# A change to a kernel

A Trainium2 kernel in raw Bass. Each change is traced through the code before it is run; then its result is given, and at the end why.

## The inputs

From the reference program:

~~~python
D_MODEL = 1024
BATCH = 1
SEQ = 512
DEPTH = 1
CHUNK = 64
LEFT_CHUNKS = 8
BAND = (LEFT_CHUNKS + 1) * CHUNK
Q_BLOCK = 128
MLA_HEADS = 8
MLA_Q_RANK = 256
MLA_KV_RANK = 128
MLA_NOPE = 64
MLA_ROPE = 32
MLA_QK = MLA_NOPE + MLA_ROPE
MLA_V = 64
ROPE_THETA = 10000.0
CA_HEADS = 8
CA_HEAD_DIM = 64
REL_CLIP = 128
D_MIX = MLA_HEADS * MLA_V + CA_HEADS * CA_HEAD_DIM
D_IN = MLA_Q_RANK + MLA_KV_RANK + MLA_ROPE + 3 * CA_HEADS * CA_HEAD_DIM
D_FF = 2816
CONV_WIDTH = 3
N_MOD = 6
EPS = 1e-6
NEG_INF = -1e30
PLE_DIM = 256
HEAD_DIM = 64
D_MIX_2 = D_MODEL
SB_HEADS = D_MIX_2 // 2 // HEAD_DIM
RET_HEADS = D_MIX_2 // 2 // HEAD_DIM
SB_WIDTH = SB_HEADS * HEAD_DIM
RET_WIDTH = RET_HEADS * HEAD_DIM
D_IN_2 = 3 * SB_WIDTH + 4 * RET_WIDTH
RET_CHUNK = 128
ROPE_BASE = 10000.0
N_EXPERTS = 32
TOP_K = 4
D_EXPERT = D_MODEL
SWIGLU_LIMIT = 7.0
SWIGLU_ALPHA = 1.702
MOE_BLOCK = 128
_drawn_inputs = setup_inputs
def setup_inputs(seed=0):
    out = dict(first_inputs(seed))
    for name, value in second_inputs(seed + 1).items():
        if name != "x":
            out[name + "_2"] = value
    return out
def setup_inputs(seed=0):
    import zlib
    import numpy as np
    out = dict(_drawn_inputs(seed))
    spreads = {}
    factors = {'g_q_latent': 5.261,
     'g_mla_q': 4.086,
     'g_mla_k': 5.913,
     'g_ca_q': 3.649,
     'g_ca_k': 4.397,
     'sb_q_gain_2': 4.136,
     'sb_k_gain_2': 4.453,
     'ret_q_gain_2': 3.098,
     'ret_k_gain_2': 3.193,
     'ret_gn_gain_2': 3.277,
     'ret_gn_bias_2': 8.282,
     'b_up_gate_2': 7.199,
     'b_down_2': 8.0,
     'g_ple_norm_2': 200.0,
     'b_router_2': 3.619}
    for name, (base, spread) in spreads.items():
        noise = np.random.default_rng([zlib.crc32(name.encode()), seed]).standard_normal(out[name].shape)
        drawn = base * np.exp(spread * noise) if base else spread * noise
        out[name] = __import__('jax').numpy.asarray(drawn.astype(out[name].dtype))
    for name, factor in factors.items():
        out[name] = (out[name] * factor).astype(out[name].dtype)
    return out
~~~

## The kernel

This version passes the check below. Parts that the changes do not touch are left out, as marked.

~~~python
import numpy as np
import concourse.bass as bass
from concourse import mybir
FP = mybir.dt.float32
BF = mybir.dt.bfloat16
FR = mybir.dt.float32r
I32 = mybir.dt.int32
U32 = mybir.dt.uint32
ALU = mybir.AluOpType
ACT = mybir.ActivationFunctionType
AX = mybir.AxisListType.X
P = 128
S = 512
NT = S // P
D = 1024
KT = D // P
# ... lines 17 to 26 left out
NE = 32
MAXSLOT = 50
TRASH = S
CW = 512
# ... lines 31 to 34 left out
SPLIT = list(range(HALVES))
# ... lines 36 to 70 left out
    at = 0
# ... lines 72 to 79 left out
def program(nc, g, out):
    where, packs, _ = constants()
    BASE = 16512
    KB = 1024
    names = [0]
    def at(off, shape, dt=FP, name=None):
        names[0] += 1
        return nc.alloc_sbuf_tensor_at(f"{name or 't'}_{names[0]}", shape, dt, offset=BASE + int(off))
    ring = [at(s * 16 * KB, [P, CHUNK], name=f"ring{s}") for s in range(RING_D)]
    x = at(64 * KB, [P, NT, D], name="x")
# ... lines 90 to 92 left out
    gate_a = at(96 * KB, [P, D], name="gate_a")
    gate_m = at(100 * KB, [P, D], name="gate_m")
# ... lines 95 to 115 left out
    R = 112 * KB
# ... lines 117 to 130 left out
    junk = at(R + 66 * KB, [P, D], name="junk")
    xn = [at(R + 70 * KB, [P, D], name="xn0"), at(R + 74 * KB, [P, D], name="xn1")]
    xn_mlp = [at(R + 8 * KB, [P, D], name="xn_mlp0"), at(R + 12 * KB, [P, D], name="xn_mlp1")]
# ... lines 134 to 160 left out
    gbias = at(R, [P, 2, D], name="gbias")
# ... lines 162 to 202 left out
    grow_f = at(R + 56 * KB, [P, D], name="grow_f")
    pp = at(R + 32 * KB, [P, NT, D], name="pp")
    bsum = at(R, [NE, 2 * D], name="bsum")
    brem = at(R + 12 * KB, [NE, 2 * D], name="brem")
    btmp = at(R + 66 * KB, [NE, D], name="btmp")
    tmpx = at(R + 54 * KB, [P, CW], name="tmpx")
    zero = at(R + 62 * KB, [P, D], name="zero")
    HALF = CHUNK // 2
    stage_at = [32 * KB, 40 * KB, 48 * KB, 56 * KB, 0, 8 * KB, 16 * KB, 24 * KB, 64 * KB, 72 * KB, 80 * KB, 88 * KB]
    stage = [at(o, [P, HALF], name=f"stage{i}") for i, o in enumerate(stage_at)]
    w_lo = [at(o, [P, HALF], FR, name=f"w_lo{i}") for i, o in enumerate(stage_at)]
    w_hi = [at(R + 8 * i * KB, [P, HALF], FR, name=f"w_hi{i}") for i in range(TOPS)]
    gate_hi = [at((32 + 8 * i) * KB, [P, HALF], FR, name=f"gate_hi{i}") for i in range(4)]
    rows = at(R + 48 * KB, [P, D], name="rows")
    xeT = [at(R + 52 * KB, [P, KT, P], FR, name="xeT_hi"), at(R + 91 * KB + 512, [P, KT, P], FR, name="xeT_lo")]
    ea = at(R + 56 * KB, [P, D], name="ea")
    eaT = [at(R + 60 * KB, [P, KT, P], FR, name="eaT_hi"), at(R + 76 * KB, [P, KT, P], FR, name="eaT_lo")]
    ey = at(R + 64 * KB, [P, D], name="ey")
    el = [at(R + (72 + 2 * i) * KB, [P, CW], name=f"el{i}") for i in range(2)]
    pick = at(R + 80 * KB, [P, NT, P], BF, name="pick")
# ... lines 223 to 229 stand in the diff
    def cc(n):
        return conc[:, where[n][0]:where[n][0] + where[n][1]]
    T = [96 * KB]
    def take_T(shape, dt=FP, name=None):
        t = at(T[0], shape, dt, name)
        T[0] += -(-int(np.prod(shape[1:])) * (2 if dt == BF else 4) // 32) * 32
        return t
    logits = take_T([P, NT, NE], name="logits")
    top8 = take_T([P, NT, 8], name="top8")
    topi = take_T([P, NT, 8], U32, name="topi")
    topf = take_T([P, NT, 8], name="topf")
    gate4 = take_T([P, NT, 4], name="gate4")
    chosen = take_T([P, NT, NE], BF, name="chosen")
    gate_of = take_T([P, NT, NE], name="gate_of")
    rank = take_T([P, NT, NE], name="rank")
    eqk = take_T([P, NT, NE], name="eqk")
    nblk = take_T([P, 4, NE], name="nblk")
    ends = take_T([P, NE], name="ends")
    slot_f = take_T([P, 3, MAXSLOT], name="slot_f")
# ... lines 249 to 267 left out
    xo = [at(R + (48 + 4 * i) * KB, [P, D], name=f"xo{i}") for i in range(2)]
    fgate = [at(R + (56 + 4 * i) * KB, [P, D], name=f"fgate{i}") for i in range(2)]
    hn_d = nc.dram_tensor("hn_rows", [S + P, D], FP).ap()
    acc_d = nc.dram_tensor("moe_sum", [S + P, D], FP).ap()
    pp_d = nc.dram_tensor("ple_rows", [S, D], FP).ap()
# ... lines 273 to 312 left out
    chunk(("ple",), (0, 2, D, cols(w["w_ple_proj_2"], 0, D)))
# ... lines 314 to 326 left out
    before = [max((j for j in range(i) if place[j] == place[i]), default=None) for i in range(ND)]
# ... lines 328 to 360 left out
    def product(label, b=None):
        if b is None:
            b = rot[0] % 8
            rot[0] += 1
        order.append((label, b))
# ... lines 366 to 443 left out
        product(("rO", n), 2 + n % 2)
        if n < NT - 1:
            product(("rkv", n), 4)
        if n:
            product(("oT", 3, n - 1), 7)
    product(("oT", 3, NT - 1), 7)
    for n in range(2):
        for t in range(NT):
            product(("wout2", n, t))
    for t in range(NT):
        product(("pT", t))
    for t in range(NT):
        for n in range(2):
            product(("ple", t, n))
        for j in range(2):
            product(("xT", 3, t, j))
    product(("router",))
    product(("rank",))
    product(("rows0",), 5)
# ... lines 463 to 469 stand in the diff
    for label, b in order:
        assert label not in bank_of, label
        uses[b] += 1
        told[b] += label[0] != "O"
        bank_of[label] = (b, uses[b], told[b])
    FU, TK = list(told), list(uses)
    late, late_uses = [], [0] * 8
    for t in range(NT):
        for n in range(2):
            late.append((("add", t, n), (2 * t + n) % 8))
    for t in range(NT):
        for j in range(2):
            late.append((("xT", 4, t, j), (2 * t + j) % 8))
    for t in range(NT):
        for n in range(2):
            late.append((("gate", t, n), (2 * t + n) % 8))
    for label, b in late:
        late_uses[b] += 1
        bank_of[label] = (b, late_uses[b], late_uses[b])
# ... lines 489 to 523 left out
    s_zero, s_zd, s_acc = sem("zeros"), sem("zeros_out"), sem("moe_sum_init")
    s_hn = [sem(f"hn_rows_out{i}") for i in range(2)]
    s_route, s_slots, s_b3 = sem("choices_gates_parts"), sem("slot_table"), sem("expert_bias_split")
    s_pick, s_idx, s_got, s_hotu = (sem(n) for n in (
# ... lines 528 to 531 left out
    s_bdn = sem("down_bias_in")
# ... lines 533 to 555 left out
    def full(eng, label):
        b, n, m = bank_of[label]
        eng.wait_ge((late_full if label in late else bank_full)[b], m)
        return bank[b]
# ... lines 560 to 562 left out
    def take(ins, label):
        ins.then_inc((late_taken if label in late else bank_taken)[bank_of[label][0]], 1)
# ... lines 565 to 602 left out
    def top_before(i, h):
        n = SPLIT.index(h)
        if isinstance(i, int):
            left = [(j, k) for j in range(i + 1) for k in SPLIT if (k < 8 or j) and (j, k) < (i, h) and top_of(k) == top_of(h)]
            return left[-1] if left else None
# ... lines 608 to 612 left out
    with nc.Block() as block:
        @block.sync
        def _(sp):
# ... lines 616 to 661 left out
            for n, c in enumerate((2, 5)):
                src = v["b_ada"][0, c * D:(c + 1) * D]
                sp.dma_start(gbias[:, n, :], row_bcast(src, D)).then_inc(s_gb, 16)
# ... lines 665 to 678 left out
            sp.dma_start(grow_f[:, :], row_bcast(v["g_ffn_norm_2"][0, :], D)).then_inc(s_grf, 16)
            sp.dma_start(wrt[:, :, :], w["w_router_2"].rearrange("(k p) n -> p k n", p=P)).then_inc(s_wrt, 16)
            sp.dma_start(brt[:, :], row_bcast(v["b_router_2"][0, :], NE)).then_inc(s_wrt, 16)
            sp.dma_start(ptok[:, :, :], v["p_2"][0, 0].rearrange("(t p) n -> p t n", p=P)).then_inc(s_ptok, 16)
            sp.dma_start(conc[:, :], v["consts"][:, packs["c"][0]:packs["c"][0] + packs["c"][1]]).then_inc(s_conc, 16)
            sp.dma_start(bsum[:, :], v["b_up_gate_2"][0]).then_inc(s_bsum, 16)
            def expert(h, e, down):
                k0 = h % 2 * (D // 2)
                if down:
                    c = h // 2 % 2
                    src = v["w_down_2"][0, bass.ds(e, 1), k0:k0 + D // 2, c * CW:(c + 1) * CW]
                else:
                    c = UP_ORDER[h // 2]
                    src = v["w_up_gate_2"][0, bass.ds(e, 1), k0:k0 + D // 2, c * CW:(c + 1) * CW]
                src = src.rearrange("e (k p) n -> p (e k) n", p=P)
                sp.dma_start(stage[h][:, :].rearrange("p (k n) -> p k n", k=KT // 2), src).then_inc(stage_in[h], 16)
            full(sp, ("wout2", 1, NT - 1))
            for h in range(8):
                if h % 2 == 0:
                    slot = (2, 3, 0, 1)[h // 2]
                    used(max(i for i in range(ND) if place[i] == slot))
                expert(h, 0, False)
# ... lines 701 to 715 stand in the diff
                half_done(sp, nb - 1, h)
                expert(h, d, True)
            for j in range(4):
                h = GATES_AT + j
                half_done(sp, nb - 1, h)
                src = cols(w["w_ple_gate_2"], j // 2 * CW, CW, j % 2 * (KT // 2), KT // 2)
                sp.dma_start(stage[h][:, :].rearrange("p (k n) -> p k n", k=KT // 2), src).then_inc(stage_in[h], 16)
            half_done(sp, nb - 1, 11)
            sp.dma_start(pp[:, :, :], pp_d.rearrange("(t p) n -> p t n", p=P)).then_inc(s_ppb, 16)
            for t in range(NT):
                sp.wait_ge(s_out, t + 1)
                sp.dma_start(out[0, t * P:(t + 1) * P, :], xo[t % 2][:, :]).then_inc(s_stored[t % 2], 16)
            for parity in range(2):
                sp.wait_ge(s_stored[parity], 16 * NT // 2)
        @block.gpsimd
        def _(pool):
            link = Chain(pool, chain_g)
            v = g
            pool.dma_start(posi[:, 0, :].unsqueeze(2), v["positions"].rearrange("a (t p) -> p t a", p=P), allow_slow_non_contiguous=True).then_inc(s_pos, 16)
            pool.dma_start(posi[:, 1, :].unsqueeze(2), v["positions_2"].rearrange("a (t p) -> p t a", p=P), allow_slow_non_contiguous=True).then_inc(s_pos, 16)
# ... lines 736 to 760 left out
            for t in range(NT):
                pool.wait_ge(s_xr, 3 * NT + t + 1)
                pool.dma_start(acc_d[t * P:(t + 1) * P, :], x[:, t, :]).then_inc(s_acc, 16)
            for t in range(NT):
                taken(pool, ("ple", t, 1))
                pool.dma_start(pp_d[t * P:(t + 1) * P, :], pp[:, t, :]).then_inc(s_pp, 16)
                pool.wait_ge(s_xn, 3 * NT + t + 1)
                pool.dma_start(hn_d[t * P:(t + 1) * P, :], xn[t % 2][:, :]).then_inc(s_hn[t % 2], 16)
            pool.wait_ge(s_zd, 16)
            pool.wait_ge(s_scat, 16)
            for parity in range(2):
                pool.wait_ge(s_hn[parity], 16 * NT // 2)
            pool.wait_ge(s_acc, 16 * NT)
            def gather():
                pool.indirect_dma_start(out=rows[:, :], out_offset=None, in_=hn_d[:, :],
                                        in_offset=bass.IndirectOffsetOnAxis(ap=idx_in[:, 0:1], axis=0)).then_inc(s_got, 16)
            def scatter():
                pool.indirect_dma_start(out=acc_d[:, :], out_offset=bass.IndirectOffsetOnAxis(ap=idx_out[:, 0:1], axis=0),
                                        in_=ey[:, :], in_offset=None, compute_op=ALU.add).then_inc(s_scat, 16)
            def output_stands(i):
                pool.wait_ge(bank_taken[4], TK[4] + 1 + i)
                pool.wait_ge(bank_taken[5], TK[5] + 1 + i)
                pool.wait_ge(s_ix, i + 1)
# ... lines 784 to 796 stand in the diff
                pool.wait_ge(s_idx, i + 2)
                pool.wait_ge(bank_full[6], 2 * i + FU[6])
                pool.wait_ge(bank_full[7], 3 * i + (FU[7] + 2))
# ... lines 800 to 805 stand in the diff
            pool.nop().then_inc(s_held, 1)
            for t in range(NT):
                pool.dma_start(x[:, t, :], acc_d[t * P:(t + 1) * P, :]).then_inc(s_back[t], 16)
        @block.scalar
        def _(act_e):
            link = Chain(act_e, chain_a)
            fn = nc.scalar.activation
            def copy_out(dst, label, src=None, scale=None):
                b = full(act_e, label)
                src = b[:, 0:dst.shape[-1]] if src is None else src(b)
                if scale is None:
                    take(fn(dst, src, ACT.Copy), label)
                else:
                    take(fn(dst, src, ACT.Copy, scale=scale), label)
            def norm(nz, between=None, squared=None, then=None):
                for t in range(NT):
                    if nz == 0:
                        act_e.wait_ge(s_x[t], 16)
                    else:
                        act_e.wait_ge(s_xr, nz * NT + t + 1)
                    k = nz * NT + t
                    link(fn(junk[:, :], x[:, t, :], ACT.Square, accum_out=stat[:, k:k + 1]))
                    fn(stat[:, 20 + k:21 + k], stat[:, k:k + 1], ACT.Sqrt, scale=1.0 / D, bias=eps[:, 0:1]).then_inc(s_sq, 1)
# ... lines 829 to 831 left out
                for t in range(NT):
# ... lines 833 to 836 left out
                    if nz == 3:
                        take(fn(hT[:, 0:4, t * P:(t + 1) * P], blk3(b[:, :]), ACT.Copy), label)
                        continue
                    for k in range(4):
                        a, sh = norm_cols(nz, k)
                        o, i = hT[:, k, t * P:(t + 1) * P], b[:, k * P:(k + 1) * P]
                        ins = fn(o, i, ACT.Identity, scale=a, bias=sh) if sh is not None else fn(o, i, ACT.Copy, scale=a)
                    take(ins, label)
# ... lines 845 to 850 left out
            def hT_hi(nz, t):
# ... lines 852 to 854 left out
                fn(dst[:, :, t * P:(t + 1) * P], hT[:, :, t * P:(t + 1) * P], ACT.Copy).then_inc(s_thi, 1)
            def top(label, *hs_):
                for h in hs_:
# ... lines 858 to 861 left out
                    fn(dst, src, ACT.Copy).then_inc(s_top, 1)
# ... lines 863 to 865 left out
            def attention(kind, PR, PT, also=None):
                base = {0: 0, 1: 1, 2: 0}[kind] * 4 * H
                for s in range(4 * H + OT_LAG[kind] + 1):
                    if s < 4 * H:
                        t, h = divmod(s, H)
                        n = (t + 1) * P
                        if kind < 2:
# ... lines 873 to 881 left out
                            else:
# ... lines 883 to 885 left out
                                take(fn(Pb[:, 0:n], b[:, 0:n], ACT.Exp, bias=c, scale=hs[:, 3 * 32 + s:3 * 32 + s + 1], accum_out=total), ("S", 1, s))
                    if kind == 2 and s < 4 * H:
# ... lines 888 to 895 left out
                        take(fn(W1[:, 0:n], b[:, 0:n], ACT.Sigmoid, scale=-1.0), ("S", 2, s))
                    i = s - (4 if kind == 2 else 2)
                    if 0 <= i < 4 * H:
# ... lines 899 to 902 left out
                        take(fn(PT[i % 2][:, 0:i // H + 1, :], b[:, 0:n].rearrange("p (a b) -> p a b", b=P), ACT.Copy), ("T", kind, i))
# ... lines 904 to 908 left out
            def out_T(kind, t):
# ... lines 910 to 912 left out
                if kind == 0:
                    take(fn(hT[:, 4:8, cols_t], blk3(b[:, :]), ACT.Copy), label)
                else:
                    dst = hT_top[1][:, 0:4, cols_t] if kind == 1 else out_top[kind - 2][:, :, cols_t]
                    fn(dst, blk3(b[:, :]), ACT.Copy).then_inc(s_ohi, 1)
            act_e.nop().then_inc(s_hi, BEHIND)
            act_e.wait_ge(s_mset, 2)
            b = full(act_e, ("cT",))
            take(fn(cvec[:, :], b[:, 0:8], ACT.Silu), ("cT",))
            copy_out(modrow[0][:, :], ("ada", 0))
            b = full(act_e, ("vecs",))
            fn(vec[:, 8:NV], b[:, 8:NV], ACT.Copy)
            fn(vec[:, VEC1:VEC1 + CWA], b[:, VEC1:VEC1 + CWA], ACT.Copy)
            take(fn(vec[:, VEC2:VEC2 + 2 * FB + 48], b[:, VEC2:VEC2 + 2 * FB + 48], ACT.Copy), ("vecs",))
# ... lines 927 to 944 left out
            for t in range(NT):
                label = ("latT", t)
                b = full(act_e, label)
                for j in range(3):
                    ins = fn(latT[:, j, t * P:(t + 1) * P], b[:, j * P:(j + 1) * P], ACT.Copy, scale=vec[:, VQL + j:VQL + j + 1])
                take(ins, label)
# ... lines 951 to 955 left out
            for t in range(NT):
                label = ("caT", 1, t)
                b = full(act_e, label)
                for par in range(2):
                    hp = slice(par * HD, (par + 1) * HD)
                    ins = fn(cakz[hp, par::2, t * P:(t + 1) * P], blk3(b[hp, :]), ACT.Copy, scale=vec[hp, VCK:VCK + 1])
                take(ins, label)
# ... lines 963 to 966 left out
            for t in range(NT):
                for n in range(2):
# ... lines 969 to 971 left out
                    fn(kv[:, t, 4 * n:4 * n + 4, HD:2 * HD], heads_[:, :, 0:NOPE], ACT.Copy)
                    take(fn(kv[:, t, 4 * n:4 * n + 4, 0:HD], heads_[:, :, NOPE:], ACT.Copy), label)
# ... lines 974 to 989 left out
            def while_attending(s):
                if 8 <= s < 12:
                    cols_t = slice((s - 8) * P, (s - 7) * P)
                    fn(hT_top[1][:, 4:8, cols_t], hT[:, 4:8, cols_t], ACT.Copy).then_inc(s_ohi, 1)
# ... lines 994 to 999 left out
            def up_hi(c, gv):
# ... lines 1001 to 1007 left out
                fn(u_hi[gv][:, :, :], up_half(c, gv), ACT.Copy).then_inc(s_uhi, 1)
            up_hi(0, 0)
            up_hi(0, 1)
            def act_hi(k):
# ... lines 1012 to 1014 left out
                fn(act_top[k][:, :], act[:, k, :], ACT.Copy).then_inc(s_ahi, 1)
# ... lines 1016 to 1047 left out
            for c in range(7):
# ... lines 1049 to 1056 left out
                if c == 3:
# ... lines 1058 to 1060 left out
                    for t in range(NT):
                        label = ("sbT", 1, t)
                        b = full(act_e, label)
                        for par in range(2):
                            hp = slice(par * HD, (par + 1) * HD)
                            ins = fn(sbkz[hp, par::2, t * P:(t + 1) * P], blk3(b[hp, :]), ACT.Copy, scale=vec[hp, VSK:VSK + 1])
                        take(ins, label)
# ... lines 1068 to 1081 left out
            def embedding(t):
                for u in range(NT) if t == 0 else ():
                    label = ("pT", u)
                    b = full(act_e, label)
                    take(fn(pT[:, :, u * P:(u + 1) * P], blk3(b[:, 0:2 * P], 2), ACT.Copy), label)
# ... lines 1087 to 1089 left out
            def tiles_T(dst, k6, k7):
                for j, (b, k) in enumerate(((6, k6), (7, k7))):
                    act_e.wait_ge(bank_full[b], k)
                    fn(dst[0][:, 4 * j:4 * j + 4, :], blk3(bank[b][:, :]), ACT.Copy).then_inc(s_xhi, 1)
            def split_hi(i, *hs_):
                for h in hs_:
# ... lines 1096 to 1099 left out
                    fn(w_hi[top_of(h)][:, :], src[:, :], ACT.Copy).then_inc(s_hi, 1)
# ... lines 1101 to 1108 left out
                fn(place_of[:, :], rank[:, :, bass.ds(k, 1)], ACT.Identity, bias=slot_f[:, 2, slot_at(s)]).then_inc(s_place, 1)
                return k
            def gate_column(s, k, k7):
                act_e.wait_ge(bank_taken[7], k7)
                fn(gate3[:, :], picked[:, 3:].rearrange("p (k e) -> p e k", k=3)[:, bass.ds(k, 1), :], ACT.Copy,
                   accum_out=gates[:, slot_at(s)]).then_inc(s_gcol, 1)
            def output(i, n, scattered=None):
                if n == 0:
                    act_e.wait_ge(s_scat, scattered)
                    act_e.wait_ge(s_gcol, i + 1)
                act_e.wait_ge(bank_full[4 + n], FU[4 + n] + 1 + i)
                act_e.nop().then_inc(s_held, 1)
                fn(ey[:, n * CW:(n + 1) * CW], bank[4 + n][:, :], ACT.Copy,
                   scale=gates[:, bass.ds(i, 1)]).then_inc(bank_taken[4 + n], 1)
            act_e.wait_ge(s_b3, 1)
            act_e.wait_ge(s_conc, 16)
            fn(tri[:, :], cc("tri"), ACT.Copy).then_inc(s_tri, 1)
            split_hi(0, 0, 1, 2, 3)
            act_e.wait_ge(s_top8, 1)
            fn(gate4[:, :, :], gate4[:, :, :], ACT.Exp).then_inc(s_ge, 1)
# ... lines 1129 to 1137 stand in the diff
            act_e.wait_ge(s_slots, 1)
            k = place(1)
            split_hi(0, 6)
            gate_column(1, k, TK[7] + 3)
            k = place(2)
            split_hi(0, 7)
            glu_parts(0, 0)
            split_hi(1, 0)
# ... lines 1146 to 1151 stand in the diff
            with act_e.Fori(1, nb) as i:
                split_hi(i, 4, 5, 6, 7)
                tiles_T(eaT, 2 * i + (FU[6] + 1), 3 * i + (FU[7] + 3))
                k = place(i + 2)
                split_hi(i, 8, 9)
                glu_parts(i, 0)
                split_hi(i, 10, 11)
                gate_column(i + 2, k, 3 * i + (TK[7] + 4))
                split_hi(i + 1, 0, 1)
                tiles_T(xeT, 2 * i + (FU[6] + 2), 3 * i + (FU[7] + 5))
                glu_parts(i, 1)
                split_hi(i + 1, 2)
                output(i - 1, 0, 16 * i)
                split_hi(i + 1, 3)
                output(i - 1, 1)
            tiles_T(eaT, 2 * nb + (FU[6] + 1), 3 * nb + (FU[7] + 3))
            fn(stat[:, 95:96], eps[:, 0:1], ACT.Sqrt)
            def last_rows(n):
                if n == 0:
                    act_e.wait_ge(s_gcol, nb)
                act_e.wait_ge(bank_full[4 + n], nb + FU[4 + n])
                act_e.nop().then_inc(s_held, 1)
                fn(ea[:, n * CW:(n + 1) * CW], bank[4 + n][:, :], ACT.Copy, scale=gates[:, bass.ds(nb - 1, 1)]).then_inc(s_last, 1)
            def gate_top(j):
# ... lines 1176 to 1180 left out
                fn(gate_hi[j][:, :], src[:, :], ACT.Copy).then_inc(s_top, 1)
            def square(t):
# ... lines 1183 to 1185 left out
                fn(stat[:, 20 + k:21 + k], stat[:, k:k + 1], ACT.Sqrt, scale=1.0 / D, bias=eps[:, 0:1]).then_inc(s_sq, 1)
            def columns(t):
                label = ("xT", 4, t, 0)
                b = full(act_e, label)
                for k in range(4):
                    ins = fn(hT[:, k, t * P:(t + 1) * P], b[:, k * P:(k + 1) * P], ACT.Copy, scale=norm_cols(4, k)[0])
                take(ins, label)
                cols_t = slice(t * P, (t + 1) * P)
                taken(act_e, label)
                fn(hT_top[3][:, 0:4, cols_t], hT[:, 0:4, cols_t], ACT.Copy).then_inc(s_thi, 1)
                taken(act_e, ("xT", 4, t, 1))
                fn(hT_top[3][:, 4:8, cols_t], hT[:, 4:8, cols_t], ACT.Copy).then_inc(s_thi, 1)
            def gate_out(t):
                for n in range(2):
# ... lines 1200 to 1203 left out
                    take(fn(fgate[t % 2][:, n * CW:(n + 1) * CW], b[:, :], ACT.Sigmoid), label)
# ... lines 1205 to 1223 left out
        def _(pe):
# ... lines 1225 to 1327 left out
            pe.nop().then_inc(half_read[4], 1)
            pe.nop().then_inc(half_read[5], 1)
# ... lines 1330 to 1501 left out
            w_ple = part(slot, 0, 2, D)
# ... lines 1503 to 1513 left out
                    ins = tr(b[:, j * P:(j + 1) * P], ptok[:, t, j * P:(j + 1) * P])
                publish(ins, ("pT", t))
            norm(3, embedding)
            pe.wait_ge(s_wrt, 32)
            b = acquire(("router",))
            for t in range(NT):
                hT_stands(3, t)
                for k in range(KT):
                    ins = mm(b[:, t * NE:(t + 1) * NE], hT[:, k, t * P:(t + 1) * P], wrt[:, k, :], start=k == 0, stop=k == KT - 1)
            publish(ins, ("router",))
            pe.wait_ge(s_tri, 1)
            pe.wait_ge(s_route, 1)
            b = acquire(("rank",))
            for t in range(NT + 1):
                for j in range(min(t + 1, NT)):
                    ins = mm(b[:, t * NE:(t + 1) * NE], tri[:, :] if j == t else ones[:, :], chosen[:, j, :], start=j == 0, stop=j == min(t, NT - 1))
            publish(ins, ("rank",))
            pe.wait_ge(s_route, 2)
            b = acquire(("gT",))
# ... lines 1533 to 1542 stand in the diff
            def find(i, k7):
                pe.wait_ge(bank_taken[7], k7)
                pe.wait_ge(s_pick, i + 1)
                for t in range(NT):
                    ins = mm(bank[7][:, 0:3 + 3 * NE], pick[:, t, :], found3[:, t, :], start=t == 0, stop=t == NT - 1)
                ins.then_inc(bank_full[7], 1)
            def turn(src, k6, k7):
                for b, k, j in ((6, k6, 0), (7, k7, 1)):
                    pe.wait_ge(bank_taken[b], k)
                    for m in range(4):
                        ins = tr(bank[b][:, m * P:(m + 1) * P], src[:, (4 * j + m) * P:(4 * j + m + 1) * P])
                    ins.then_inc(bank_full[b], 1)
            def fill(b, lhs, bcol, i, h0):
                hi, lo = lhs
                if bcol is not None:
                    mm(bank[b][:, :], hot[:, :], bias3[:, bcol:bcol + CW], start=True, stop=False)
                for h in (h0, h0 + 1):
                    pe.wait_ge(s_lo, split_no(i, h))
                    wh, wl = (a[:, :].rearrange("p (k n) -> p k n", k=KT // 2) for a in (w_hi[top_of(h)], w_lo[h]))
                    for k in range(KT // 2):
# ... lines 1563 to 1567 left out
            def up(i, j):
                if j == 0:
                    pe.wait_ge(bank_taken[6], TK[6] + 1 if isinstance(i, int) else 2 * i + TK[6])
                    pe.wait_ge(bank_taken[7], 3 * i + (TK[7] + 2))
                    pe.wait_ge(s_hotu, i + 1)
                c = UP_ORDER[j]
                pe.wait_ge(bank_taken[c], TK[c] + i)
                fill(c, xeT, c * CW, i, 2 * j)
            def down(i, at_, h0, k6, k7):
                pe.wait_ge(bank_taken[6], k6)
                pe.wait_ge(bank_taken[7], k7)
                for n in range(2):
                    pe.wait_ge(bank_taken[4 + n], TK[4 + n] + i)
                    fill(4 + n, eaT, None, at_, h0 + 2 * n)
            def turn_ea(i, k6, k7):
                for j in range(2):
                    pe.wait_ge(bank_taken[j], TK[j] + 1 + i)
                turn(ea, k6, k7)
            pe.wait_ge(s_pick, 1)
            b = acquire(("rows0",))
# ... lines 1588 to 1597 stand in the diff
            find(1, TK[7] + 2)
            up(0, 1)
            up(0, 2)
            find(2, TK[7] + 3)
# ... lines 1602 to 1607 stand in the diff
                up(i, 0)
                turn_ea(i - 1, 2 * i + TK[6], 3 * i + (TK[7] + 2))
                up(i, 1)
                up(i, 2)
                find(i + 2, 3 * i + (TK[7] + 3))
                up(i, 3)
                pe.wait_ge(s_got, 16 * i + 32)
                turn(rows, 2 * i + (TK[6] + 1), 3 * i + (TK[7] + 4))
                down(i - 1, i, 8, 2 * i + (TK[6] + 1), 3 * i + (TK[7] + 3))
            turn_ea(nb - 1, 2 * nb + TK[6], 3 * nb + (TK[7] + 2))
            down(nb - 1, nb, 0, 2 * nb + (TK[6] + 1), 3 * nb + (TK[7] + 3))
            pe.wait_ge(s_lhot, 1)
            pe.wait_ge(s_last, 2)
            for t in range(NT):
                for n in range(2):
                    b = acquire(("add", t, n))
                    publish(mm(b[:, :], last_hot[:, t * P:(t + 1) * P], ea[:, n * CW:(n + 1) * CW], start=True, stop=True), ("add", t, n))
            def rows_T(t):
                pe.wait_ge(s_xn, 4 * NT + t + 1)
                for j in range(2):
# ... lines 1628 to 1651 left out
        def _(dve):
            link = Chain(dve, chain_v)
            ve = nc.vector
            dve.nop().then_inc(s_lo, BEHIND)
            tt, ts, stt = ve.tensor_tensor, ve.tensor_scalar, ve.scalar_tensor_tensor
            def norm(nz, columns=None, then=None):
                def back(t):
                    label = ("xT", nz, t, 1)
                    b = full(dve, label)
                    if nz == 3:
                        take(ve.tensor_copy(hT[:, 4:8, t * P:(t + 1) * P], blk3(b[:, :])), label)
# ... lines 1663 to 1667 left out
                    take(ins, label)
                for t in range(NT):
# ... lines 1670 to 1672 left out
                    if t >= 2:
                        full(dve, ("xT", nz, t - 2, 1))
                        if nz == 3:
                            dve.wait_ge(s_hn[t % 2], 16 * (t // 2))
# ... lines 1677 to 1693 left out
            def hT_lo(nz, t):
# ... lines 1695 to 1697 left out
                tt(lo[:, :, cols_t], hT[:, :, cols_t], hi[:, :, cols_t].bitcast(FP), ALU.subtract).then_inc(s_tlo, 1)
            def low(label, *hs_):
                for h in hs_:
                    dve.wait_ge(s_top, half_no[label, h] + 1)
                    src, dst, hi, _, _ = half_cols(label, h)
                    tt(dst, src, hi.bitcast(FP), ALU.subtract).then_inc(s_low, 1)
            def out_low(kind, t):
                cols_t = slice(t * P, (t + 1) * P)
                dve.wait_ge(s_ohi, 4 * kind + t + 1)
                if kind == 0:
                    tt(hT_low[:, 4:8, cols_t], hT[:, 4:8, cols_t], hT_top[1][:, 4:8, cols_t].bitcast(FP), ALU.subtract).then_inc(s_olo, 1)
# ... lines 1709 to 1712 left out
                take(tt(hT_low[:, k0:k0 + 4, cols_t], blk3(bank[bank_of[label][0]][:, :]), hi.bitcast(FP), ALU.subtract), label)
# ... lines 1714 to 1726 left out
            def rope(x1, x2, trig, j, scratch, shape):
# ... lines 1728 to 1735 left out
                link(tt(x1, x1, a, ALU.subtract))
# ... lines 1737 to 1746 left out
            def attention(kind, PR, PT, o, also=None):
                for s in range(4 * H + OT_LAG[kind] + 1):
                    if s < 4 * H:
# ... lines 1750 to 1752 left out
                        if kind == 0:
# ... lines 1754 to 1760 left out
                            take(stt(L[:, lo:n], b[:, lo:n], SM_CA, bias[:, h, (0 if t else P):2 * P], ALU.mult, ALU.add), ("S", 0, s))
# ... lines 1762 to 1774 left out
                    if 0 <= i < 4 * H and i % H == H - 1:
# ... lines 1776 to 1782 left out
                        if kind == 2:
                            take(ve.tensor_copy(o[t % 2][:, :, :], src), label)
                        else:
                            link(ve.reciprocal(den[:, :], soft[:, 16 + 8 * (t % 2):24 + 8 * (t % 2)]))
                            take(tt(o[t % 2][:, :, :], src, bc(den[:, :], 2, [P, H, HD]), ALU.mult), label)
                        taken(dve, label)
                        dve.nop().then_inc(s_o, 1)
# ... lines 1790 to 1829 left out
            def ada_col(c):
                b = full(dve, ("adaT", c))
                take(tt(mod[:, 4 * c:4 * c + 4], blk3(b[:, :])[:, :, 0], vec[:, VBA + 4 * c:VBA + 4 * c + 4], ALU.add), ("adaT", c))
# ... lines 1833 to 1865 left out
            dve.nop().then_inc(s_ms, 1)
# ... lines 1867 to 1894 left out
            link(tt(x1, x1, u1, ALU.subtract))
# ... lines 1896 to 1913 left out
            def while_chunked(s):
# ... lines 1915 to 1931 left out
                if s == 13:
                    link(tt(q1, q1, turned[0][:, :, :, :], ALU.subtract))
# ... lines 1934 to 1968 left out
            for h in range(H):
                label = ("mT", 1, h)
                b = full(dve, label)
                take(ts(mT[1][:, h, :], b[0:QK, :], vec[0:QK, VMK:VMK + 1], None, ALU.mult), label)
# ... lines 1973 to 1987 left out
            def residual(name, gate, ahead=(None, None)):
                for n in range(2):
                    if ahead[n]:
                        ahead[n]()
                    for t in range(NT):
# ... lines 1993 to 1995 left out
                        if gate is None:
                            take(tt(xs, b[:, :], xs, ALU.add), label)
                            taken(dve, label)
                            if n:
                                dve.nop().then_inc(s_xr, 1)
                            continue
                        take(tt(tmpx[:, :], b[:, :], gate[:, n * CW:(n + 1) * CW], ALU.mult), label)
# ... lines 2003 to 2009 left out
            dve.nop().then_inc(s_xr, NT)
            residual("wout", gate_a, (lambda: low(("wout", 1), 0), lambda: low(("wout", 1), 1)))
            norm(1)
            def up_lo(c, gv):
                dve.wait_ge(s_uhi, 2 * c + gv + 1)
                tt(u_lo[gv][:, :, :], up_half(c, gv), u_hi[gv][:, :, :].bitcast(FP), ALU.subtract).then_inc(s_ulo, 1)
            up_lo(0, 0)
            up_lo(0, 1)
            def act_lo(k):
                dve.wait_ge(s_ahi, k + 1)
                tt(act_low[:, k, :], act[:, k, :], act_top[k][:, :].bitcast(FP), ALU.subtract).then_inc(s_alo, 1)
            for i in range(FB + 1):
# ... lines 2022 to 2025 left out
                if i < FB:
                    for gv, dst in ((0, cgate), (1, cval)):
# ... lines 2028 to 2035 left out
                        take(stt(d[:, 2:], b[:, 0:S - 2], vec[:, VEC1 + j:VEC1 + j + 1], d[:, 2:], ALU.mult, ALU.add), label)
# ... lines 2037 to 2040 left out
                    dve.nop().then_inc(s_taps, 1)
# ... lines 2042 to 2091 left out
            dve.nop().then_inc(s_kd, 1)
# ... lines 2093 to 2096 left out
            for n in range(NT):
                for j in range(2):
# ... lines 2099 to 2104 left out
                    take(tt(rS[:, j::2, :], blk3(b[:, :]), dmat[:, j::2, :], ALU.mult), label)
                if n < NT - 1:
# ... lines 2107 to 2120 left out
                    take(ins, label)
                    taken(dve, label)
                    dve.nop().then_inc(s_st, 1)
                label = ("rO", n)
                b = full(dve, label)
                take(ve.tensor_copy(gy[:, :, :], b[:, :].rearrange("p (h d) -> p h d", h=H)), label)
# ... lines 2127 to 2130 left out
                link(tt(gy[:, :, :], gy[:, :, :], bc(st, 2, [P, H, HD]), ALU.subtract))
# ... lines 2132 to 2151 left out
            for c in range(2):
                part_ = slice(c * D, (c + 1) * D)
                for k in range(3):
                    b3 = bias3[k * NE:(k + 1) * NE, part_]
                    if k:
                        left, before = (bsum, btmp) if k == 1 else (brem, bsum)
                        back3 = before[:, :] if k == 1 else before[:, part_]
                        link(ve.tensor_tensor(brem[:, part_], left[:, part_], back3, ALU.subtract))
# ... lines 2160 to 2162 left out
            dve.nop().then_inc(s_b3, 1)
# ... lines 2164 to 2167 left out
            def split_lo(i, *hs_):
                for h in hs_:
                    dve.wait_ge(s_hi, split_no(i, h))
                    tt(w_lo[h][:, :], stage[h][:, :], w_hi[top_of(h)][:, :].bitcast(FP), ALU.subtract).then_inc(s_lo, 1)
            split_lo(0, 0, 1, 2)
# ... lines 2173 to 2180 left out
            take(tt(logits[:, :, :], b[:, 0:NT * NE].rearrange("p (t e) -> p t e", t=NT), bc(brt[:, :], 1, [P, NT, NE]), ALU.add), ("router",))
# ... lines 2182 to 2185 left out
            tt(gate4[:, :, :], top8[:, :, 0:4], top8[:, :, 0:1].broadcast_to([P, NT, 4]), ALU.subtract).then_inc(s_top8, 1)
# ... lines 2187 to 2192 left out
            ve.tensor_reduce(chosen[:, :, :], by_expert, AX, ALU.max).then_inc(s_route, 1)
# ... lines 2194 to 2197 left out
            dve.wait_ge(s_route, 1)
            link(tt(eq4[:, :, :, :], eq4[:, :, :, :], gate4[:, :, :].unsqueeze(3).broadcast_to(wide), ALU.mult))
            link(ve.tensor_reduce(gate_of[:, :, :], by_expert, AX, ALU.add))
            dve.nop().then_inc(s_route, 1)
            parts3 = [found3[:, :, 3 + k * NE:3 + (k + 1) * NE] for k in range(3)]
# ... lines 2203 to 2206 left out
            def rest_T(dst, n):
                for j, b in enumerate((6, 7)):
                    dve.wait_ge(s_xhi, n + j + 1)
                    k = slice(4 * j, 4 * j + 4)
                    tt(dst[1][:, k, :], blk3(bank[b][:, :]), dst[0][:, k, :].bitcast(FP), ALU.subtract).then_inc(bank_taken[b], 1)
            def found(i, k):
                if i is not None:
                    dve.wait_ge(s_gcol, i)
                dve.wait_ge(bank_full[7], k)
                ve.tensor_copy(picked[:, :], bank[7][:, 0:3 + 3 * NE]).then_inc(bank_taken[7], 1)
            def index(i, k, got):
                dve.wait_ge(bank_taken[7], k)
                stt(idx_f[:, 0:1], picked[:, 2:3], cc("no_trash"), picked[:, 1:2], ALU.mult, ALU.add).then_inc(s_empty, 1)
                dve.wait_ge(s_empty, i + 1)
                ts(idx_f[:, 1:2], idx_f[:, 0:1], picked[:, 0:1], cc("trash"), ALU.add, ALU.add).then_inc(s_row, 1)
                dve.wait_ge(s_row, i + 1)
                ve.tensor_copy(idx_all[:, slot_at(i)], idx_f[:, 1:2]).then_inc(s_gate, 1)
                if got is not None:
                    dve.wait_ge(s_got, got)
                ve.tensor_copy(idx_in[:, :], idx_f[:, 1:2]).then_inc(s_idx, 1)
            b = full(dve, ("rank",))
            link(ve.tensor_copy(cntp[:, :], b[:, NT * NE:(NT + 1) * NE]))
            take(tt(rank[:, :, :], b[:, 0:NT * NE].rearrange("p (t e) -> p t e", t=NT), chosen[:, :, :], ALU.mult), ("rank",))
# ... lines 2230 to 2241 stand in the diff
            stt(idx_f[:, 0:1], picked[:, 2:3], cc("no_trash"), picked[:, 1:2], ALU.mult, ALU.add).then_inc(s_empty, 1)
            dve.wait_ge(s_empty, 1)
            ts(idx_f[:, 1:2], idx_f[:, 0:1], picked[:, 0:1], cc("trash"), ALU.add, ALU.add).then_inc(s_row, 1)
# ... lines 2245 to 2250 stand in the diff
            link(tt(nblk[:, 0, :], nblk[:, 0, :], nblk[:, 3, :], ALU.add))
# ... lines 2252 to 2258 stand in the diff
            link(ve.reduce_sum(slot_f[:, 0, :], cmp[:, :, :], axis=AX))
            link(ts(slot_f[:, 0, :], slot_f[:, 0, :], NE - 1.0, None, ALU.min))
            link(tt(cmp[:, :, :], cmp[:, :, :], bc(ends[:, :], 1, shape), ALU.mult))
            rest_T(xeT, 0)
            link(ve.tensor_reduce(slot_f[:, 1, :], cmp[:, :, :], AX, ALU.max))
            link(tt(slot_f[:, 2, :], cc("slots"), slot_f[:, 1, :], ALU.subtract))
# ... lines 2265 to 2270 stand in the diff
                ts(el[j][:, :], el[j][:, :], -6.0, 8.0, ALU.max, ALU.min).then_inc(s_lin, 1)
                dve.wait_ge(s_lin, 4 * i + (2 * j + 1))
                stt(el[j][:, :], e_, S_MAX, el[j][:, :], ALU.min, ALU.mult).then_inc(s_lin, 1)
                dve.wait_ge(s_lin, 4 * i + (2 * j + 2))
                stt(e_, bank[j][:, :], 7.0, el[j][:, :], ALU.min, ALU.mult).then_inc(bank_taken[j], 1)
            def hot_row(dst, s_, s):
                ts(dst[:, :], cc("pmod")[0:3 * NE, :], slot_f[0:3 * NE, 0, slot_at(s_)], None, ALU.is_equal).then_inc(s, 1)
            dve.wait_ge(s_slots, 1)
            build(1)
            split_lo(0, 4, 5)
            found(1, FU[7] + 3)
            index(1, TK[7] + 3, 16)
            build(2)
            split_lo(0, 6, 7)
            glu(0, 0)
            found(2, FU[7] + 4)
            index(2, TK[7] + 4, 32)
            split_lo(1, 0, 1)
            glu(0, 1)
            rest_T(xeT, 2)
            hot_row(hot, 1, s_hotu)
            split_lo(1, 2, 3)
            nb = n_slots(dve)
            with dve.Fori(1, nb) as i:
                split_lo(i, 4, 5)
                rest_T(eaT, 4 * i)
                split_lo(i, 6, 7)
                build(i + 2)
                split_lo(i, 8, 9)
# ... lines 2300 to 2302 left out
                split_lo(i, 10, 11)
                rest_T(xeT, 4 * i + 2)
                hot_row(hot, i + 1, s_hotu)
                split_lo(i + 1, 0, 1)
# ... lines 2307 to 2310 left out
                split_lo(i + 1, 2, 3)
# ... lines 2312 to 2314 left out
            def gate_low(j):
                dve.wait_ge(s_top, len(half_no) + j + 1)
                tt(w_lo[GATES_AT + j][:, :], stage[GATES_AT + j][:, :], gate_hi[j][:, :].bitcast(FP), ALU.subtract).then_inc(s_low, 1)
            def add(t):
                dve.wait_ge(s_back[t], 16)
                for n in range(2):
# ... lines 2321 to 2323 left out
                    take(tt(xs, b[:, :], xs, ALU.add), label)
                taken(dve, label)
                dve.nop().then_inc(s_xr, 1)
# ... lines 2327 to 2333 left out
            def columns(t):
# ... lines 2335 to 2338 left out
                take(ins, label)
                cols_t = slice(t * P, (t + 1) * P)
                for j in range(2):
                    dve.wait_ge(s_thi, 3 * NT + 2 * t + j + 1)
                    ks = slice(4 * j, 4 * j + 4)
                    tt(hT_low[:, ks, cols_t], hT[:, ks, cols_t], hT_top[3][:, ks, cols_t].bitcast(FP), ALU.subtract).then_inc(s_tlo, 1)
# ... lines 2345 to 2382 left out
def kernel(**inputs):
# ... lines 2384 to 2389 left out
    out = nc.dram_tensor("out", (1, S, D), FP, kind="ExternalOutput").ap()
# ... lines 2391 to 2393 left out
~~~

## The check

Each version is built for the chip and then run in the instruction-level simulator with its race detector on. The run must end, and the outputs must be finite and agree with the reference within bounds. A version can fail by a data race, a semaphore race, a deadlock, NaN or inf, wrong values, a read of memory that it has not written, or a refusal by the build. The simulator fills memory that was never written with NaN and refuses most reads of bytes that still belong to an earlier tile.

## Change 1, to the kernel above

~~~diff
--- before.py
+++ after.py
@@ -223,7 +223,7 @@
     found3 = at(R + 81 * KB, [P, NT, 3 + 3 * NE], BF, name="found3")
     last_hot = at(R + 80 * KB, [P, S], name="last_hot")
     bias3 = at(R + 82 * KB, [3 * NE, 2 * D], BF, name="bias3")
-    bdn = at(R + 70 * KB, [NE, D], name="bdn")
+    bdn = at(R + 76 * KB, [NE, D], name="bdn")
     gatesT = at(R + 66 * KB, [NE, S], name="gatesT")
     bdg = at(80 * KB, [P, NT, D], name="bdg")
     conc = at(R + 88 * KB, [P, packs["c"][1]], name="conc")
@@ -463,7 +463,7 @@
     product(("gT",), 6)
     for t in range(NT):
         for n in range(2):
-            product(("bd", t, n), (4, 5, 0, 2, 1, 3, 4, 5)[2 * t + n])
+            product(("bd", t, n), 4 + n)
     uses = [0] * 8
     told = [0] * 8
     bank_of = {}
@@ -701,15 +701,17 @@
             sp.wait_ge(s_acc, 16 * NT)
             sp.wait_ge(s_xn, 4 * NT)
             full(sp, ("router",))
-            sp.wait_ge(s_hn[0], 16 * NT // 2)
+            for parity in range(2):
+                sp.wait_ge(s_hn[parity], 16 * NT // 2)
             sp.dma_start(bdn[:, :], v["b_down_2"][0]).then_inc(s_bdn, 16)
             sp.wait_ge(s_slots, 1)
-            sp.wait_ge(s_acc, 32 * NT)
             nb = n_slots(sp)
             with sp.Fori(1, nb) as i:
                 e, d = slot_reg(sp, 0, i, NE - 1), slot_reg(sp, 0, i - 1, NE - 1)
                 for h in range(HALVES):
                     half_done(sp, i - 1, h)
+                    if h == 10:
+                        sp.wait_ge(s_acc, 32 * NT)
                     expert(h, e if h < 8 else d, h >= 8)
             d = slot_reg(sp, 0, nb - 1, NE - 1)
             for h in range(4):
@@ -784,13 +786,12 @@
                 pool.nop().then_inc(s_held, 1)
             pool.wait_ge(s_idx, 1)
             gather()
+            pool.wait_ge(s_idx, 2)
+            gather()
             for t in range(NT):
                 for n in range(2):
                     taken(pool, ("bd", t, n))
                 pool.dma_start(acc_d[t * P:(t + 1) * P, :], bdg[:, t, :], accum_op=ALU.add).then_inc(s_acc, 16)
-            pool.wait_ge(s_idx, 2)
-            gather()
-            pool.wait_ge(s_acc, 32 * NT)
             pool.wait_ge(s_slots, 1)
             nb = n_slots(pool)
             with pool.Fori(1, nb) as i:
@@ -800,6 +801,7 @@
                 pool.nop().then_inc(s_held, 1)
                 gather()
                 output_stands(i - 1)
+                pool.wait_ge(s_acc, 32 * NT)
                 scatter()
             pool.wait_ge(s_scat, nb * 16)
             pool.wait_ge(bank_full[4], nb + (FU[4] - 1))
@@ -1129,9 +1131,6 @@
             act_e.wait_ge(s_pp, 16 * NT)
             split_hi(0, 4, 5)
             take(fn(gatesT[:, :], full(act_e, ("gT",))[0:NE, :], ACT.Copy), ("gT",))
-            for t in range(NT):
-                for n in range(2):
-                    take(fn(bdg[:, t, n * CW:(n + 1) * CW], full(act_e, ("bd", t, n))[:, :], ACT.Copy), ("bd", t, n))
             act_e.wait_ge(bank_taken[7], TK[7] + 1)
             fn(gate3[:, :], picked[:, 3::NE], ACT.Copy, accum_out=gates[:, 0:1]).then_inc(s_gcol, 1)
             tiles_T(xeT, FU[6] + 1, FU[7] + 2)
@@ -1146,6 +1145,9 @@
             gate_column(2, k, TK[7] + 4)
             split_hi(1, 1)
             tiles_T(xeT, FU[6] + 2, FU[7] + 5)
+            for t in range(NT):
+                for n in range(2):
+                    take(fn(bdg[:, t, n * CW:(n + 1) * CW], full(act_e, ("bd", t, n))[:, :], ACT.Copy), ("bd", t, n))
             glu_parts(0, 1)
             split_hi(1, 2, 3)
             nb = n_slots(act_e)
@@ -1533,10 +1535,10 @@
             for t in range(NT):
                 ins = tr(b[0:NE, t * P:(t + 1) * P], gate_of[:, t, :])
             publish(ins, ("gT",))
-            def down_bias(ts_):
+            def down_bias():
                 taken(pe, ("gT",))
                 pe.wait_ge(s_bdn, 16)
-                for t in ts_:
+                for t in range(NT):
                     for n in range(2):
                         b = acquire(("bd", t, n))
                         publish(mm(b[:, :], gatesT[:, t * P:(t + 1) * P], bdn[:, n * CW:(n + 1) * CW], start=True, stop=True), ("bd", t, n))
@@ -1588,10 +1590,8 @@
             for t in range(NT):
                 ins = mm(b[:, 0:3], pick[:, t, :], found3[:, t, 0:3], start=t == 0, stop=t == NT - 1)
             publish(ins, ("rows0",))
-            down_bias((0,))
             pe.wait_ge(s_route, 3)
             find(0, TK[7])
-            down_bias((1, 2, 3))
             pe.wait_ge(s_got, 16)
             turn(rows, TK[6], TK[7] + 1)
             up(0, 0)
@@ -1602,6 +1602,7 @@
             up(0, 3)
             pe.wait_ge(s_got, 32)
             turn(rows, TK[6] + 1, TK[7] + 4)
+            down_bias()
             pe.wait_ge(s_slots, 1)
             nb = n_slots(pe)
             with pe.Fori(1, nb) as i:
@@ -2230,12 +2231,8 @@
             taken(dve, ("rank",))
             link(ts(rank[:, :, :], rank[:, :, :], -1.0, None, ALU.add))
             tt(pick[:, :, :], bc(cc("iota")[:, 0:P], 1, [P, NT, P]), rank[:, :, 0:1].broadcast_to([P, NT, P]), ALU.is_equal).then_inc(s_pick, 1)
-            for k in range(3):
-                left = eqk if k else gate_of
-                link(ve.tensor_copy(parts3[k], left[:, :, :]))
-                if k < 2:
-                    link(tt(eqk[:, :, :], left[:, :, :], parts3[k], ALU.subtract))
-            dve.nop().then_inc(s_route, 1)
+            link(ve.tensor_copy(parts3[0], gate_of[:, :, :]))
+            link(tt(eqk[:, :, :], gate_of[:, :, :], parts3[0], ALU.subtract))
             b = full(dve, ("rows0",))
             take(ve.tensor_copy(picked[:, 0:3], b[:, 0:3]), ("rows0",))
             taken(dve, ("rows0",))
@@ -2245,6 +2242,9 @@
             dve.wait_ge(s_row, 1)
             ve.tensor_copy(idx_in[:, :], idx_f[:, 1:2]).then_inc(s_idx, 1)
             ve.tensor_copy(idx_all[:, 0:1], idx_f[:, 1:2]).then_inc(s_gate, 1)
+            link(ve.tensor_copy(parts3[1], eqk[:, :, :]))
+            link(tt(eqk[:, :, :], eqk[:, :, :], parts3[1], ALU.subtract))
+            ve.tensor_copy(parts3[2], eqk[:, :, :]).then_inc(s_route, 1)
             for k in range(1, 4):
                 link(ts(nblk[:, k, :], cntp[:, :], float(k * P), None, ALU.is_gt))
             link(tt(nblk[:, 0, :], nblk[:, 1, :], nblk[:, 2, :], ALU.add))
@@ -2252,7 +2252,6 @@
             link(ts(nblk[:, 0, :], nblk[:, 0, :], 1.0, None, ALU.add))
             link(ve.tensor_tensor_scan(ends[:, :], one[:, 0:1].broadcast_to([P, NE]), nblk[:, 0, :], 0.0, ALU.mult, ALU.add))
             found(None, FU[7] + 1)
-            split_lo(0, 3)
             shape = [P, MAXSLOT, NE]
             dve.wait_ge(s_acc, 16 * NT)
             link(tt(cmp[:, :, :], bc(ends[:, :], 1, shape), bc(cc("slots"), 2, shape), ALU.is_le))
@@ -2265,6 +2264,7 @@
             link(ts(slot_f[:, 2, :], slot_f[:, 2, :], -float(P), None, ALU.mult))
             link(ve.tensor_copy(slot_i[:, :, :], slot_f[:, :, :]))
             ve.tensor_copy(nb_i[:, :], ends[:, NE - 1:NE]).then_inc(s_slots, 1)
+            split_lo(0, 3)
             def glu(i, j):
                 e_ = ea[:, j * CW:(j + 1) * CW]
                 dve.wait_ge(bank_taken[2 + j], TK[2 + j] + 1 + i)
~~~

### Trace

1. The hunks in order.
- `bdn` moves from R+70 KB to R+76 KB; it is 4 KB on 32 partitions.
- The eight "bd" products go to banks 4 and 5 only. They used 4,5,0,2,1,3,4,5.
- SP waits on both `s_hn` before loading `bdn`. Its `s_acc >= 32*NT` moves from before the loop to h == 10.
- Pool: gather 2 moves ahead of the `bdg` accumulates. The `s_acc` 128 wait moves to just before `scatter()`.
- ACT: the `bdg` copies move from after `gatesT` to between `tiles_T(xeT, FU[6]+2, FU[7]+5)` and `glu_parts(0, 1)`.
- PE: `down_bias()` becomes one block after the second `turn(rows)`.
- DVE: parts 1 and 2 of `found3` move after the first index. `s_route` 3 now rides on the last copy.
- DVE: `split_lo(0, 3)` moves after `s_slots`.

2. Space around `bdn`, R+76..80. `xn[1]` is R+74..78, `xn[0]` R+70..74, `el` R+72..76, `pick` from R+80, `eaT_lo` R+76..80. Is `xn[1]` still being read when `bdn` lands? PE transposes of it precede the router product, and `full(sp, ("router",))` follows them because matmuls complete in order. The stores to `hn_d` are covered by the new `s_hn[1]` wait, 32 = 2 x 16. Closed. Whether a short-lived tensor occupies R+78..80 is in omitted declarations.

3. `bdn` is now read late, after glu(0,0) has written `el` at R+72..76. The old place shared R+72..74 with `el[0]`; the new one does not. First write of `eaT_lo`: `rest_T(eaT, 4 * i)` at i=1 waits `s_xhi` 5, from `tiles_T(eaT, FU[6]+3, FU[7]+6)`. That needs PE's `turn_ea(0, ...)`, issued after `down_bias()`. The bias matmuls are finished by then.

4. `gatesT`, R+66..68, also lives longer. `ey` is R+64..68, first written by `output(0, ...)` in the loop after `bank_full[4] >= FU[4]+1`. That value comes from PE's `down(0, 1, ...)`, later than `down_bias()`. `zero` ends at R+66. No overlap in time.

5. `bdg` is 80..96 KB. `stage_at` gives stage 8 and 9 at 64 and 72 KB, 10 and 11 at 80 and 88 KB, 8 KB each. Can SP load over `bdg` before the accumulate has read it? At i=1, h=8 and 9 touch only the `x` bytes, whose stores were awaited with `s_acc >= 64`. h=10 waits `s_acc >= 128`, which is 64 plus four adds of 16, all landed; h=11 follows on the same queue. `cmp` is written after `s_acc` 64 and last read before `s_slots`, which SP awaits. The removed pre-loop wait is replaced where needed.

6. `s_acc` meanings. Pool waits 64 before anything can issue an accumulate, so waits for 64 elsewhere can be met only by all four stores. The value 128 is the final total, so sharing one semaphore among four adds in flight is harmless. The adds hit disjoint row tiles of `acc_d`. `scatter()` must not run beside them, and `pool.wait_ge(s_acc, 32 * NT)` stands right before it on every trip.

7. Gather 2 earlier: are `rows` still being transposed? `s_idx` 2 comes from `index(1, ..., 16)` after `found(1, FU[7] + 3)`. Bank 7 fulls are find 0 (+1), turn (+2), find 1 (+3). So the first turn has completed. `idx_in` is rewritten only after `s_got >= 16`. Gather 3 waits `bank_full[6] >= FU[6]+2` and `bank_full[7] >= FU[7]+5`, which is the second turn. Both closed.

8. Bank counts. TK and FU are computed from the list. Banks 0..3 lose their bd use, so `up(0, j)` waits for the last use before it. Banks 4 and 5 get four bd uses each; `rows0` on bank 5 is listed and issued before bd. `down(0, 1, ...)` waits `bank_taken[4] >= TK[4]`, all four copied. `output(0, 0)` waits FU[4]+1 and `output_stands(0)` waits TK[4]+1. bd(1,0) acquires bank 4 after bd(0,0) is taken; the body of `acquire` is omitted, but it is the same helper as for every label. No collision is visible.

9. Deadlock around the moved blocks. PE's second turn waits `s_got` 32, bank 6 at TK+1 (rest_T 0), and bank 7 at TK+4. Those bank 7 takes are found 0, rest_T, found 1, found 2. All lie before DVE's glu(0,1). Pool has issued gather 2 before it blocks on the bd copies. ACT's `tiles_T` then completes, and the bd copies alternate with PE. Only then come `glu_parts(0, 1)` and DVE's glu(0,1) and `rest_T(xeT, 2)`. PE at i=1 waits for those after `down_bias`. Pool gets past the adds, and SP reaches h=10 with `s_acc` rising independently of it. No cycle.

10. `s_bdn` depends on router, both `s_hn` and earlier stores, none of which waits for PE's bias product. SP then awaits `s_slots`. That needs gather 1, turn 0 and ACT's first `tiles_T`, now without bd copies ahead of it. Fine.

11. `found3` parts: part 0 from `gate_of`, eqk = gate_of - part 0, part 1 from eqk, eqk -= part 1, part 2 from eqk. This is the same arithmetic. Dependent steps are linked. `find(0)` waits `s_route` 3, on the completing last copy, with parts 0 and 1 earlier and linked. `rows0` reads only columns 0:3, bytes 0..5; parts begin at byte 6. In between, `rows0` needs `s_pick` 1 and `s_route` 2, not 3.

12. `split_lo(0, 3)`: the order on `s_lo` stays 0,1,2,3,4,5, so `split_no` still matches. Does anything before `s_slots` need half 3? PE's turn precedes all `up` calls; `up(0, 1)` with halves 2 and 3 comes later, and `find(1)` precedes it. ACT's halves 4 and 5 come before the slot table and `split_hi(0, 6)` after it. That ordering has no visible dependence on half 3, although the `split_hi` waits are omitted.

13. Operands: ACT reads fp32 PSUM and writes SBUF; the accumulate is issued from GpSimd, where the Trainium skill places accumulating DMAs. The slot loop runs at least 32 blocks because every expert gets `nblk + 1`, so the scatter wait always executes.

14. Weighing: no fault follows from the printed lines. The riskiest new access is SP loading stages 8 and 9 while `bdg` is still being drained; the `if h == 10` wait with stage offsets 80 and 88 KB closes it. The remaining doubt is the unseen tenant of R+78..80. The forecast is a pass.

Verdict before the run: it passes the check (chance of passing: 83 in 100).

### Result

The version passed the check. It also gave the right result on a Trainium2 chip.

## Why change 1 passed

A near version failed with a data race:

~~~text
RaceCondition: Single-core race (core 0)
WRITE(el0_213_261) without proper synchronization with prior op WRITE(bdn_219_267) that updates down_bias_in to 16, but this WRITE only waited on down_bias_in >= 0. The prior op is SDMA packets on HWDGE queue of SP (qSPDynamicHW) engines 0,1,2,3,4,5,6,7,8,9,10,11,12,13,14,15 (#106 on engine 0).
Prior Instruction I-477 :  SP DMACopy wait:S[hn_rows_out0]>=32 out=[dt.float32@bdn_219_267_set:[[1024, 32], [1, 1024]]] in=[dt.float32@in_b_down_2_set:[[1024, 32], [1, 1024]]] queue=qSPDynamicHW mode=Copy oob_is_err=True cce_op=AluOpType.bypass single_packet=False ant_dge_precooked=True  update:S[down_bias_in]+=16
[cut]
~~~

From that version to this one:

~~~diff
--- before.py
+++ after.py
@@ -224,5 +224,5 @@
     last_hot = at(R + 80 * KB, [P, S], name="last_hot")
     bias3 = at(R + 82 * KB, [3 * NE, 2 * D], BF, name="bias3")
-    bdn = at(R + 70 * KB, [NE, D], name="bdn")
+    bdn = at(R + 76 * KB, [NE, D], name="bdn")
     gatesT = at(R + 66 * KB, [NE, S], name="gatesT")
     bdg = at(80 * KB, [P, NT, D], name="bdg")
@@ -702,5 +702,6 @@
             sp.wait_ge(s_xn, 4 * NT)
             full(sp, ("router",))
-            sp.wait_ge(s_hn[0], 16 * NT // 2)
+            for parity in range(2):
+                sp.wait_ge(s_hn[parity], 16 * NT // 2)
             sp.dma_start(bdn[:, :], v["b_down_2"][0]).then_inc(s_bdn, 16)
             sp.wait_ge(s_slots, 1)
~~~

The place most likely to break is `bdn`. `down_bias()` now runs after `turn(rows, TK[6] + 1, TK[7] + 4)`, whose bank 7 wait needs `found(2, ...)`, which the Vector queue issues after `glu(0, 0)`. `bdn` must therefore survive the `el[0]` writes.

In the near version `bdn` was 4 KB at R+70..74 KB and `el[0]` is 2 KB at R+72..74 KB, the second half of each `bdn` row. The message names that pair: the `el0` write against the bias load, with `down_bias_in >= 0`, so no wait on the load. Before the change, the `bdg` copies stood ahead of ACT's first `tiles_T(xeT, ...)`. They consumed every bias product before `rest_T(xeT, 0)` and the slot table, hence before `glu(0, 0)`.

The line that keeps it right is `bdn = at(R + 76 * KB, [NE, D], name="bdn")`: R+76..80 KB, above `el[1]` (R+74..76) and below `pick`. This place overlaps `xn[1]` (R+74..78), which the Pool queue's DMA stores to `hn_d`, so the loop over `s_hn[parity]` with 32 each covers the two odd stores too. `eaT_lo` shares R+76..80 but is first written inside the loop, behind `turn_ea(0, ...)`, which PE issues after `down_bias()`.

The deciding rule, from the code and message: a reused address whose old accesses another engine made or issued needs a wait linking them to the new write.

The trace in hindsight. The forecast was right. Steps 2 and 3 decided it: they close `xn[1]`, `el` and `eaT_lo` against the new `bdn`.

Step 3 is false in "after glu(0,0) has written `el` at R+72..76": that call writes `el[0]` only, R+72..74.

Step 13 is false in "The slot loop runs at least 32 blocks": `Fori(1, nb)` with nb at least 32 makes at least 31 trips.

Step 14 ranks `bdg` against stages 8 and 9 first, though the near run broke at `bdn`. It is also false that the `if h == 10` wait closes that access: the wait stands after the loads of stages 8 and 9, which are clear of `bdg` by their offsets, 64..80 KB; it guards stages 10 and 11. Its doubt about R+78..80 rested on left-out declarations; the pass settles it for the simulator, and the chip's right result agrees. Step 8 leaned on the unseen `acquire`, step 12 on unseen `split_hi` waits.

To carry over. When a consumer moves later, list every tensor placed over its input's bytes and written in the added span. If the input then gets a new address, find the wait that covers each earlier tenant's last reader, DMA stores included.
